# A change to a kernel

A Trainium2 kernel in raw Bass. Each change is traced through the code before it is run; then its result is given, and at the end why.

## The inputs

From the reference program:

~~~python
D_MODEL = 1024
BATCH = 1
SEQ = 256
DEPTH = 2
MEM_TOKENS = 256
GRID_W = 64
A_HEADS = 4
A_HEAD_DIM = D_MODEL // 8
A_WIDTH = A_HEADS * A_HEAD_DIM
A_CONV = 5
A_CHUNK = 128
B_HEADS = 8
B_HEAD_DIM = D_MODEL // 16
B_WIDTH = B_HEADS * B_HEAD_DIM
NA_ROWS = 8
NA_COLS = 16
C_HEADS = 8
C_HEAD_DIM = D_MODEL // 16
C_WIDTH = C_HEADS * 2 * C_HEAD_DIM
Q_BLOCK = 128
X_HEADS = 4
X_HEAD_DIM = D_MODEL // X_HEADS
FFN_HIDDEN = -(-8 * D_MODEL // (3 * 256)) * 256
ROPE_THETA = 10000.0
LN_EPS = 1e-5
DEEPNORM_ALPHA = (2 * DEPTH) ** 0.25
DEEPNORM_BETA = (8 * DEPTH) ** -0.25
N_EVEN = (DEPTH + 1) // 2
N_ODD = DEPTH // 2
EVEN_IN = 4 * A_WIDTH + 4 * A_HEADS + 3 * B_WIDTH
STATE_NEG = -1e30
CTX_LEN = 256
HEAD_DIM = 64
GROUP_W = D_MODEL // 4
N_HEADS = GROUP_W // HEAD_DIM
N_KV_HEADS = N_HEADS // 2
GQ = N_HEADS // N_KV_HEADS
KV_W = N_KV_HEADS * HEAD_DIM
IN_W = 5 * GROUP_W + 2 * (GROUP_W + 2 * KV_W)
SHORT_CONV = 3
CONF_CONV = 31
WINDOW = 128
N_EXPERTS = 16
EPS = 1e-6
def setup_inputs(seed=0):
    out = dict(first_inputs(seed))
    for name, value in second_inputs(seed + 1).items():
        if name != "x":
            out[name + "_2"] = value
    return out
def setup_inputs(seed=0):
    import zlib
    import numpy as np
    out = dict(_drawn_inputs(seed))
    spreads = {}
    factors = {'even_rpb': 8.0,
     'odd_lambda': 7.376,
     'odd_subln_g': 7.491,
     'ada_b_2': 3.68,
     'norm1_g_2': 8.0,
     'norm2_g_2': 45.183,
     'conv_b_b_2': 64.0,
     'conv_ln_g_2': 200.0,
     'conv_ln_b_2': 200.0,
     'sink_2': 8.0,
     'q_norm_g_2': 189.024,
     'k_norm_g_2': 64.0,
     'final_g_2': 200.0,
     'conv_b_w_2': 3.478}
    for name, (base, spread) in spreads.items():
        noise = np.random.default_rng([zlib.crc32(name.encode()), seed]).standard_normal(out[name].shape)
        drawn = base * np.exp(spread * noise) if base else spread * noise
        out[name] = __import__('jax').numpy.asarray(drawn.astype(out[name].dtype))
    for name, factor in factors.items():
        out[name] = (out[name] * factor).astype(out[name].dtype)
    return out
~~~

## The kernel

This version passes the check below. Parts that the changes do not touch are left out, as marked.

~~~python
import math
from contextlib import ExitStack
import numpy as np
import concourse.bass as bass
from concourse import mybir
F32 = mybir.dt.float32
F32R = mybir.dt.float32r
ALU = mybir.AluOpType
ACT = mybir.ActivationFunctionType
AX = mybir.AxisListType
P = 128
D = 1024
KC = D // P
# ... lines 14 to 31 left out
NE = 16
# ... lines 33 to 48 left out
for _name, _n in (("ident", 128), ("rot32", 128), ("rot16", 128), ("blk64", 128), ("ones", 128), ("cos1", 256),
# ... lines 50 to 54 left out
EVENTS = ("const_in", "ident_in", "cols_in", "gate_b_in", "gate_w_in", "sink_in", "x_in", "mem_in", "ctx_in", "nab_in", "ln_row_in", "final_row_in", "xT", "proj",
# ... lines 56 to 58 left out
          "mods_rows", "mods", "diag", "gates_bc", "u_in", "uconv", "u_norm", "yb", "xhat", "hT", "hT_odd", "aff_exp", "w_hi", "w_lo", "xT_hi", "y_hi", "y_lo", "h_full", "h_hi", "gate_w_hi",
          "aff", "top", "out_dma", "ab_in", "logit_max", "router_in", "u_in2", "uvar", "ssq2", "short", "ssq_act", "spread", "folded", "x2_half", "xr", "routed", "mean_sq", "diag_read", "sel")
# ... lines 61 to 86 left out
    for layer in range(DEPTH):
# ... lines 88 to 107 left out
    for layer in range(DEPTH):
# ... lines 109 to 123 left out
    def mark(self, kind, key, n=1):
        self.count[kind] = self.count.get(kind, 0) + n
        assert (kind, key) not in self.seen, (kind, key)
# ... lines 127 to 129 left out
def build(nc, w, out, table, stop=None):
# ... lines 131 to 137 left out
    for key, _ in units:
        unit_at[key] = n
        count = 1 if key[0] != "experts" else len(moe_units(key[1])) * (NE // experts_per_group(key[1]))
# ... lines 141 to 145 left out
    with ExitStack() as ctx:
# ... lines 147 to 157 left out
        router = sb("router", [P, DEPTH, KC, NE])
# ... lines 159 to 169 left out
        aff = sb("aff", [P, T2, 2, 32])
        posT = sb("posT", [P, T2, 2, 32])
        bank = [ctx.enter_context(nc.psum_tensor(f"bank{i}", [P, 512], F32)) for i in range(8)]
        def aff_of(seqs):
            return aff[:, :, 0:seqs, 0:NE].rearrange("p t s e -> p s t e")
        def con(name):
            at, n = CONSTS[name]
            return const[:, at:at + n]
# ... lines 178 to 186 left out
        ident = con("ident")
# ... lines 188 to 220 left out
        o_ssq, o_var, o_std, o_rstd = (aff[:, :, 0, C_HEADS * i:C_HEADS * i + C_HEADS] for i in range(4))
# ... lines 222 to 235 left out
        scT = con("mlmask")[:, 0:256].rearrange("p (c s) -> p c s", c=KC)
        mods_rows = [con("mlmask")[:, 256:768], con("sel4")]
        mods_all = con("mlmask")[:, 768:960].rearrange("p (l k s) -> p l k s", l=DEPTH, k=48)
        diag = area(2048, KC, P)
# ... lines 240 to 243 left out
        row16 = sb("row16", [P, 16])
        col8 = sb("col8", [P, KC])
        bias_e = sb("bias_e", [P, 2, NE])
        spread = area(6144, 4, KC, 16)
        shifted = area(6656, 2, KC, NE)
        sel = con("cos1").rearrange("p (s m) -> p s m", s=2)
        scaled = con("sin1").rearrange("p (s c e) -> p s c e", s=2, c=KC)
        diag_2 = area(1024, KC, P)
# ... lines 252 to 268 left out
        S = {k: sem(k) for k in EVENTS}
# ... lines 270 to 277 left out
        dve_step = sem("dve_step")
        act_step = sem("act_step")
        pool_step = sem("pool_step")
        def signal(kind, key, n=1):
            marks.mark(kind, key, n)
            return S[kind], n
        def after(kind, key):
            return S[kind], marks.value(kind, key)
# ... lines 286 to 315 left out
        def full(key):
            b, n = fills[key]
            return bank_full[b], n
# ... lines 319 to 341 left out
        def block2_units(layer):
            us = []
            for s in range(2 if layer == 0 else 1):
                for kind in range(2):
                    for h in range(N_HEADS):
                        kv = h // 2
                        tok = [0, SEQ] if s == 0 else [SEQ]
                        us.append(unit(f"mix{layer}", len(us), [half(qk, 4 * kind + h % 2, kv, SEQ * s)],
# ... lines 350 to 352 left out
                                       keys=256 * len(tok), size=1024, bias=con("winmask").rearrange("p (t k) -> p t k", t=2)
# ... lines 354 to 367 left out
        def _(pe):
# ... lines 369 to 512 left out
            def to_T(key, rows, tiles):
                for t in tiles:
                    for h in range(2):
                        b = dense_bank(key + (t, h))
                        for c in range(4):
                            mm = pe.transpose(b[:, P * c:P * c + P], rows(t)[:, (4 * h + c) * P:(4 * h + c + 1) * P], ident)
# ... lines 519 to 535 left out
            def turn(u):
                pe.wait_ge(*after("probs", u["key"]))
                pr = probs_of(u)
                for part in range(u["keys"] // 256):
                    key = ("pT",) + u["key"] + (part,)
                    b = open_bank(key, (6, 1)[part])
                    for kb in range(2):
                        for t in range(2):
                            mm = pe.transpose(b[:, 256 * kb + P * t:256 * kb + P * t + P],
                                              pr[:, t, (2 * part + kb) * P:(2 * part + kb + 1) * P], ident)
# ... lines 546 to 591 left out
            for kind in range(2):
                for d in range(2):
                    for t in range(2):
                        at = 4 * (4 * kind + 2 * d + t)
                        mm = pe.transpose(g[:, at:at + 4], g_max[:, 2 * kind + d, t * P:t * P + P], ident[0:4, 0:4])
            mm.then_inc(bank_full[7], 1)
            def mlstm_scores(h):
                b = open_bank(("cb", h), 6)
                for d in range(2):
                    mm = pe.matmul(b[:, 256 * d:256 * d + 256], con("sel4")[0:4, P * h:P * h + P], g_c[:, d, :],
# ... lines 602 to 636 left out
            def norm_T(i):
                for t in range(T2):
                    for h in range(2):
                        pe.wait_ge(*after("x_ready" if h else "x_half", (i, t)))
                        b = side_bank(("xT", i, t, h))
                        for c in range(4):
                            mm = pe.transpose(b[:, P * c:P * c + P], x[:, t, (4 * h + c) * P:(4 * h + c + 1) * P], ident)
# ... lines 644 to 661 left out
            def ada_T(l, g):
                pe.wait_ge(*after("mods_rows", (l, g)))
                b = open_bank(("modsT", l, g), 4)
                for q in range(4):
                    mm = pe.transpose(b[:, P * q:P * q + P], mods_rows[g % 2][:, P * q:P * q + P], ident)
                mm.then_inc(*filled_now(("modsT", l, g)))
            second_halves(("even_out",))
            for layer in range(DEPTH):
                if layer == 1:
                    pe.wait_ge(*after("xT", (2, T2 - 1, 1)))
                    for b in range(4):
                        project_T(("odd_in", b), x_parts)
                        for j in range(2):
# ... lines 675 to 677 left out
                            pe.matmul(r[:, :], con("rot32"), raw.rearrange("p a b -> p (a b)"), start=True, stop=True)\
# ... lines 679 to 699 left out
                    def turn_o(t):
                        for g in range(2):
                            pe.wait_ge(*after("oT", ("o_norm", g, t)))
                            b = dense_bank(("oT", g, t))
                            for h in range(4):
                                mm = pe.transpose(b[:, P * h:P * h + P], o_rows[:, t, 512 * g + P * h:512 * g + P * h + P], ident)
# ... lines 706 to 737 left out
                    elif i >= 3:
                        pe.wait_ge(*after("oT", (f"mem{layer}", 1)))
                        next(first)
                attend(mem_units(layer), behind=behind_head)
                pe.wait_ge(*after("oT", (f"mem{layer}", X_HEADS - 1)))
                second_halves(("mem_o", layer))
                norm_T(n0 + 1)
                pe.wait_ge(*after("xT", (n0 + 1, T2 - 1, 1)))
                for b in range(-(-FFN // UN)):
                    width = min(UN, FFN - b * UN)
                    project_T(("gate", layer, b), x_parts, width)
                    project_T(("up", layer, b), x_parts, width)
                    if b < 4:
                        ada_rows(layer, 1 + b // 2, b % 2)
                    if b in (0, 2):
                        ada_T(layer, b // 2)
                ada_T(layer, 2)
                def hidden_ready(c):
                    if c % 2 == 0:
                        pe.wait_ge(*after("hid", (layer, c // 2)))
                if layer == DEPTH - 1:
                    project_rows(("down", layer, 0), hid_T, FC, ready=hidden_ready)
                    for t in (2, 3):
                        pe.wait_ge(*after("xhat", (0, 0, t)))
                    for j in range(4):
                        b = open_bank(("hc", j), 4 + j)
                        for c in (2 * j, 2 * j + 1):
                            for t in (2, 3):
                                at = 256 * (c % 2) + P * (t - 2)
                                mm = pe.transpose(b[:, at:at + P], ctx_hat(t)[:, c // 2, P * (c % 2):P * (c % 2) + P], ident)
                        mm.then_inc(*filled_now(("hc", j)))
                    project_rows(("down", layer, 1), hid_T, FC)
                else:
                    out_proj(("down", layer), FC, hid_T, hidden_ready)
                if layer == 0:
                    norm_T(n0 + 2)
            if stop:
                return
            for layer in range(DEPTH):
                seqs = 2 if layer == 0 else 1
                n_tok = SEQ * seqs
                tiles = range(2 * seqs)
                def gate_rows_of(kind):
                    for s in range(seqs):
# ... lines 782 to 788 stand in the diff
                    pe.wait_ge(*after("sel", 0))
                    for s in range(seqs):
                        pe.wait_ge(*after("diag", (layer, 1, s)))
                        for h in range(2):
                            mm = pe.matmul(banks[h][:, :], sel[:, s] if seqs == 2 else con("ones"),
                                           diag_2[:, 4 * h:4 * h + 4, :].rearrange("p a b -> p (a b)"), start=(s == 0), stop=(s == seqs - 1))
                            if s == seqs - 1:
                                mm.then_inc(*filled_now(("gbc", layer, 1, h)))
                        if s < seqs - 1:
                            mm.then_inc(*signal("diag_read", layer))
                def chunk_half(name, b, wb, at, s, first):
                    for c in range(KC):
                        mm = pe.matmul(b[:, SEQ * s:SEQ * s + SEQ], wb(c)[:, at:at + P], xT[:, c, SEQ * s:SEQ * s + SEQ],
                                       start=(first and c == 0), stop=(not first and c == KC - 1))
                    return mm
                if layer == 0:
                    wb0 = w_block(("in2", layer, "b"))
                    early = [(name, at, dense_bank(("c", layer, name))) for name, at in CHUNKS.items() if name[0] == "b"]
                    pe.wait_ge(*after("hT_odd", "ctx"))
                    for name, at, b in early:
                        chunk_half(name, b, wb0, at - IN2_BLOCKS[0][1], 1, True)
                    for t in range(T2):
                        pe.wait_ge(*after("xhat", (layer, 0, t)))
                    for j in range(4):
                        b = open_bank(("h", layer, 0, j), 4 + j)
                        for c in (2 * j, 2 * j + 1):
                            for t in range(T2):
                                mm = pe.transpose(b[:, 256 * (c % 2) + P * t:256 * (c % 2) + P * t + P], xhat[:, t, P * c:P * c + P], ident)
                        mm.then_inc(*filled_now(("h", layer, 0, j)))
                    pe.wait_ge(*after("hT", (layer, 0, 2)))
                    pe.wait_ge(*after("hT_odd", (layer, 0, 3)))
                    for name, at, b in early:
                        chunk_half(name, b, wb0, at - IN2_BLOCKS[0][1], 0, False)\
                            .then_inc(bank_full[fills[("c", layer, name)][0]], 1)
                        last_fill[0] = full(("c", layer, name))
                else:
                    for t in range(4):
                        pe.wait_ge(*after("xhat", (layer, 0, t)))
                    for c in range(KC):
                        b = dense_bank(("h", layer, 0, c))
                        for t in range(4):
                            mm = pe.transpose(b[:, P * t:P * t + P], xhat[:, t, P * c:P * c + P], ident)
                        mm.then_inc(*filled_now(("h", layer, 0, c)))
# ... lines 832 to 853 left out
                def square_sums2(names):
                    for name in names:
# ... lines 856 to 859 left out
                        pe.matmul(b[:, 0:n], con("blk64"), sq[:, i, 0:n], start=True, stop=True).then_inc(*filled_now(("qss", layer, name)))
                def rotations(names):
                    for name in names:
                        pe.wait_ge(*(after("proj", ("qk", layer, name)) if name[0] == "c" else after("rms", ("qk", layer, name))))
                        b = open_bank(("rot2", layer, name), 6 + int(name[2]))
                        pe.matmul(b[:, 0:SEQ], con("rot16"), qk[:, QK_AT[name], 0:SEQ], start=True, stop=True)\
                          .then_inc(*filled_now(("rot2", layer, name)))
                def turn_conv():
                    for c in range(2):
                        pe.wait_ge(*after("uconv", (layer, c)))
                    for tp in range(seqs):
                        b = open_bank(("u", layer, tp), 4 + tp)
                        for t in range(2):
                            for c in range(2):
                                mm = pe.transpose(b[:, 256 * t + P * c:256 * t + P * c + P],
                                                  sig[:, c, (2 * tp + t) * P:(2 * tp + t + 1) * P], ident)
                        mm.then_inc(*filled_now(("u", layer, tp)))
                for blk, n0, n1 in IN2_BLOCKS:
                    wb = wb0 if (layer, blk) == (0, "b") else w_block(("in2", layer, blk))
                    if blk in "dc":
# ... lines 880 to 888 left out
                        if blk == "d":
# ... lines 890 to 892 left out
                            for j in range(2):
                                for s in range(seqs):
                                    at = KC * (2 * j + s)
                                    mm = pe.matmul(b[:, at:at + KC], spread[:, 2 * j + s].rearrange("p c r -> p (c r)"), col8[:, :], start=True, stop=True)
                            for s in range(seqs):
                                at = 4 * KC + NE * s
                                mm = pe.matmul(b[:, at:at + NE], con("ones"), shifted[:, s, 0, :], start=True, stop=True)
# ... lines 900 to 910 left out
                for c in range(2):
                    b = dense_bank(("ub", layer, c))
                    for t in tiles:
                        mm = pe.transpose(b[:, P * t:P * t + P], u_rows[:, t, P * c:P * c + P], ident)
# ... lines 915 to 924 left out
                def turn_rows(k):
# ... lines 926 to 928 left out
                    for c in range(4):
                        mm = pe.transpose(b[:, P * c:P * c + P], x[:, t, 512 * nb + P * c:512 * nb + P * c + P], ident)
                    mm.then_inc(*filled_now(("xr", layer, k)))
                def route(k):
                    nb, t = divmod(k, n_half)
                    pe.wait_ge(*after("xr", (layer, k)))
                    for c in range(4):
                        mm = pe.matmul(logits[:, NE * t:NE * t + NE], turned_rows(k)[:, c, :], scaled[:, t // 2, 4 * nb + c, :],
# ... lines 937 to 956 left out
                pe.wait_ge(*after("aff", layer))
                R = 32 * (seqs - 1) + NE
                b = dense_bank(("affT", layer))
                for t in range(T2):
                    mm = pe.transpose(b[0:R, P * t:P * t + P], aff[:, t].rearrange("p s e -> p (s e)")[:, 0:R], ident)
# ... lines 962 to 965 left out
                for t in range(T2):
                    mm = pe.transpose(b[:, 64 * t:64 * t + R], picked[0:R, P * t:P * t + P], ident[0:R, 0:R])
# ... lines 968 to 1008 left out
                def group(i, before=True, more=True):
# ... lines 1010 to 1013 left out
                    for t in tiles:
                        mm = pe.transpose(bank[4][:, P * t:P * t + P], moe_pick_g[:, t, :], ident)
# ... lines 1016 to 1021 left out
                    for nb in range(2):
                        for q in range(4):
                            mm = pe.transpose(bank[4 + nb][:, P * q:P * q + P], moe_h[:, 512 * nb + P * q:512 * nb + P * q + P], ident)
# ... lines 1025 to 1029 left out
                with pe.Fori(1, NE // G - 1) as i:
                    group(i)
                group(NE // G - 1, more=False)
                scatter(NE // G - 1)
        @block.sync
        def _(sp):
# ... lines 1036 to 1049 left out
            for key, view in units:
# ... lines 1051 to 1054 left out
                if key[0] == "experts":
                    layer = key[1]
                    m, G, order = M[layer], experts_per_group(layer), moe_units(layer)
                    U, groups, homes = len(order), NE // G, first_homes(layer)
# ... lines 1059 to 1101 left out
        def _(pool):
# ... lines 1103 to 1105 left out
            pool.dma_start(router[:, :, :, :].rearrange("p l c e -> p (l c) e"), w["router_w_2"].rearrange("l (c p) e -> p (l c) e", p=P))\
                .then_inc(*signal("router_in", 0, 16))
            def norm_rows_in(i):
                if i == 0:
                    pool.wait_ge(*after("oT", ("na", B_HEADS - 1)))
                else:
                    for t in range(T2):
                        pool.wait_ge(*after("x_ready", (i - 1, t)))
                for k, name in enumerate(("ln_g", "ln_b")):
                    pool.dma_start(ln_row[:, k, :], w[name][i // 3, i % 3].partition_broadcast(P))\
                        .then_inc(*signal("ln_row_in", (i, k), 16))
            def place_of(*key):
                return place[unit_at[key]] + HI_SLOTS - 1
            at = {place_of("even_out", 0, 0): 0, place_of("mem_q", 0, 0, 0): 1, place_of("gate", 0, 0, 0): 2,
                  place_of("odd_in", 0, 0): 3, place_of("mem_q", 1, 0, 0): 4, place_of("gate", 1, 0, 0): 5}
            yields = {place[unit_at[("gate", l, 0, 0)]] + 1: ("x_ready", (3 * l + 1, T2 - 1)) for l in range(DEPTH)}
            yields.update({place[unit_at[("down", l, 0, 0)]] + 1: ("hid", (l, FC // 2 - 1)) for l in range(DEPTH)})
            yields[place[unit_at[("odd_in", 0, 0)]] + 1] = ("x_ready", (2, T2 - 1))
            for i, u in enumerate(split_units):
                if i in yields:
                    pool.wait_ge(*after(*yields[i]))
                kc, n = units[u][1].shape[1:]
                whole, lo = (r[:, slot_of(u)[0], 0:kc, 0:n] for r in (ring, ring_r))
                pool.wait_ge(*after("w_hi", u))
                for c in range(kc):
                    pool.tensor_tensor(lo[:, c], whole[:, c], hi_of(u)[:, c, 0:n], ALU.subtract).then_inc(*signal("w_lo", (u, c)))
                if i == HI_SLOTS:
                    for r in range(ROWS):
                        pool.dma_start(nab[64 * (r % 2):64 * (r % 2) + 64, r // 2, :, :].rearrange("p h (i k) -> p h i k", k=GRID_W),
                                       w["rpb_windows"][:, :, ROWS - 1 - r:2 * ROWS - 1 - r, :]).then_inc(*signal("nab_in", r, 16))
                if i in at:
                    norm_rows_in(at[i])
                if i == place_of("gate", 0, 0, 0):
                    pool.dma_start(lam_raw.rearrange("p a b -> p (a b)"), w["odd_lambda"][0].rearrange("a b -> (a b)").partition_broadcast(P))\
                        .then_inc(*signal("lam_in", 0, 16))
            if stop:
                return
            for t in range(T2):
                pool.wait_ge(*after("x_ready", (5, t)))
            steps = [0]
            def link(ins):
                steps[0] += 1
                ins.then_inc(pool_step, 1)
# ... lines 1149 to 1158 stand in the diff
            for s in range(2):
                ins = pool.memset(slots[:, s, :, s, :], 1.0)
            ins.then_inc(*signal("sel", 0))
            pool.wait_ge(*after("router_in", 0))
            for layer in range(DEPTH):
                seqs = 2 if layer == 0 else 1
                pool.wait_ge(*after("mods", layer))
                gate_diag(layer, 0, seqs)
                for j, v in enumerate((gain[:, 1], shift(layer, 1))):
                    for s in range(seqs):
                        ins = pool.tensor_tensor(spread[:, 2 * j + s], v[:, :, s:s + 1].to_broadcast([P, KC, 16]),
                                                 row16[:, :].unsqueeze(1).to_broadcast([P, KC, 16]), ALU.mult)
                for s in range(seqs):
                    pool.tensor_tensor(scaled[:, s], router[:, layer, :, :], gain[:, 1, :, s:s + 1].to_broadcast([P, KC, NE]), ALU.mult)
                    ins = pool.tensor_tensor(shifted[:, s], router[:, layer, :, :], shift(layer, 1)[:, :, s:s + 1].to_broadcast([P, KC, NE]), ALU.mult)
                for n in (4, 2, 1):
                    link(ins)
                    ins = pool.tensor_tensor(shifted[:, 0:seqs, 0:n, :], shifted[:, 0:seqs, 0:n, :], shifted[:, 0:seqs, n:2 * n, :], ALU.add)
                ins.then_inc(*signal("spread", layer))
                if layer == 1:
                    pool.wait_ge(*after("x2", (0, 1, 3)))
                    pool.dma_start(g_row[:, 1, :], w["final_g_2"].partition_broadcast(P)).then_inc(*signal("final_row_in", 0, 16))
                for i in range(2):
                    b, c = (y_lo[:, j, 0:SEQ * seqs].rearrange("p (s k) -> p s k", k=SEQ) for j in (i, 2 + i))
                    z = z_pad[:, i, 0:seqs]
                    at = 6 * layer + i
                    pool.wait_ge(*after("ab_in", (layer, 5)))
                    tmp = xT[:, i, 0:SEQ * seqs].rearrange("p (s k) -> p s k", k=SEQ)
                    link(pool.tensor_tensor(z[:, :, 1:1 + SEQ], z[:, :, 1:1 + SEQ], c, ALU.mult))
                    link(pool.tensor_scalar(c, z[:, :, 0:SEQ], col("conv_a", at), None, ALU.mult))
                    for j in (1, 2):
                        link(pool.tensor_scalar(tmp, z[:, :, j:j + SEQ], col("conv_a", at + 2 * j), None, ALU.mult))
                        link(pool.tensor_tensor(c, c, tmp, ALU.add))
                    link(pool.tensor_tensor(b, b, c, ALU.mult))
                pool.sem_inc(*signal("short", layer))
                pool.wait_ge(*after("oT", block2_units(layer)[-1]["key"]))
                gate_diag(layer, 1, seqs)
        @block.scalar
        def _(act):
            steps = [0]
            def link(ins):
                steps[0] += 1
                ins.then_inc(act_step, 1)
                act.wait_ge(act_step, steps[0])
# ... lines 1203 to 1493 left out
            for layer in range(DEPTH):
# ... lines 1495 to 1497 left out
                def gate_rows():
                    for s in range(seqs):
                        for h in range(2):
                            evac(("gbc", layer, 0, s, h), g_row[:, s, 512 * h:512 * h + 512])
                    done("gates_bc", (layer, 0))
                def gate_slots():
                    for t in tiles:
                        act.wait_ge(*after("x2", (layer, 0, t)))
                    for h in range(2):
                        evac(("gbc", layer, 1, h), g_slot[:, 512 * h:512 * h + 512])
# ... lines 1508 to 1569 left out
                link(act.activation(bias_e[:, 0:seqs, :].rearrange("p s e -> p (s e)"), bank_of(key)[:, at:at + NE * seqs], ACT.Copy))
# ... lines 1571 to 1617 left out
                act.activation(small[:, 0, 15:16], con("ones")[:, 0:1], ACT.Exp)
# ... lines 1619 to 1622 left out
                with act.Fori(0, NE // G) as i:
# ... lines 1624 to 1637 left out
        def _(dve):
            steps = [0]
            def link(ins):
                steps[0] += 1
                ins.then_inc(dve_step, 1)
                dve.wait_ge(dve_step, steps[0])
# ... lines 1644 to 1647 left out
            def ada_T(l, g):
# ... lines 1649 to 1652 left out
                bias = cols[:, at:at + 16].rearrange("p (j q) -> p j q", j=4).unsqueeze(3).to_broadcast([P, 4, 4, 2])
                dst = mods_all[:, l, 16 * g:16 * g + 16, :].rearrange("p (j q) s -> p j q s", j=4)
                link(dve.tensor_tensor(dst, src, bias, ALU.add))
# ... lines 1656 to 1660 left out
            def modulation(layer):
                for kind, name in enumerate(("n1", "n2")):
                    sc = mods_all[:, layer, 24 * kind + 8:24 * kind + 16, :]
                    n = col(name, 8 * layer, 8).unsqueeze(2).to_broadcast([P, KC, 2])
                    ins = dve.scalar_tensor_tensor(gain[:, kind], sc, 1.0, n, ALU.add, ALU.mult)
                link(ins)
                done("mods", layer)
            def residual_norm(i, key):
                def add_up(nb, t):
# ... lines 1670 to 1672 left out
                    link(dve.scalar_tensor_tensor(b, xs, ALPHA, b, ALU.mult, ALU.add))
# ... lines 1674 to 1676 left out
                for t in range(T2):
                    add_up(1, t)
                    link(dve.bn_aggr(mv[:, t, :], stats[:, t, :, :].rearrange("p a b -> p (a b)")))
                    dve.tensor_scalar(mv[:, t, 1:2], mv[:, t, 1:2], LN_EPS, None, ALU.add).then_inc(*signal("var", (i, t)))
# ... lines 1681 to 1689 left out
                    for nb in range(2):
                        dve.wait_ge(dve_step, centred[nb])
                        k = key + (nb, "out", t)
                        dve.scalar_tensor_tensor(x[:, t, 512 * nb:512 * nb + 512], bank_of(k)[:, :], rstd[:, t:t + 1],
                                                 ln_row[:, 1, 512 * nb:512 * nb + 512], ALU.mult, ALU.add)\
# ... lines 1695 to 1709 left out
            def maxima(u):
# ... lines 1711 to 1714 left out
                for part in range(parts):
# ... lines 1716 to 1719 left out
                    if u["bias"] is not None:
                        n = u["bias"].shape[2]
                        link(dve.scalar_tensor_tensor(pr[:, ts, 0:n], src[:, :, 0:n], u["scale"], u["bias"][:, ts, :], ALU.mult, ALU.add))
# ... lines 1723 to 1726 left out
                    link(dve.tensor_reduce(small[:, m, 6:8][:, ts], src, AX.X, ALU.max))
# ... lines 1728 to 1735 left out
            def normalise(u):
                m, pr = u["n"] % 2, probs_of(u)
                dve.wait_ge(*after("probs_exp", u["key"]))
                if u["sink"] is not None:
                    link(dve.tensor_tensor(small[:, m, 2:4], small[:, m, 2:4], small[:, m, 4:6], ALU.add))
# ... lines 1741 to 1771 left out
            def gates():
                dve.wait_ge(*after("gate_b_in", 0))
                dve.wait_ge(*after("xT", ("mem", T2 - 1, 1)))
                for kind, dst in ((0, g_in), (1, g_forget)):
                    dve.wait_ge(*full(("gates", kind)))
                    src = bank_of(("gates", kind))[0:4, :].rearrange("p (d k) -> p d k", d=2)
                    for d in range(2):
                        ins = dve.tensor_scalar(dst[:, d, :], src[:, d, :], gate_b[:, 2 * kind + d:2 * kind + d + 1], None, ALU.add)
# ... lines 1780 to 1783 left out
                dve.tensor_scalar(g_tmp, g_tmp, 1.0, None, ALU.add).then_inc(*signal("gate_ln1", 0))
# ... lines 1785 to 1788 left out
                for d in range(2):
                    ins = dve.tensor_tensor_scan(along(g_tmp, d), g_one[:, :], along(g_forget, d), 0.0, ALU.mult, ALU.add)
# ... lines 1791 to 1809 left out
            for c in range(8):
                dve.wait_ge(*after("proj", ("even_in", c // 4, "out", c // 2 % 2)))
                link(dve.tensor_scalar(qkT[:, c, :], qk_pad[:, c, 0:SEQ], col("conv", c), None, ALU.mult))
                for j in range(1, A_CONV):
                    ins = dve.scalar_tensor_tensor(qkT[:, c, :], qk_pad[:, c, j:j + SEQ], col("conv", 8 * j + c), qkT[:, c, :],
                                                   ALU.mult, ALU.add)
# ... lines 1816 to 1820 left out
            mlmask = con("mlmask").rearrange("p (d t k) -> p d t k", d=2, t=2)
            def decays(h):
# ... lines 1823 to 1825 left out
                for d in range(2):
                    cb = bank_of(("cb", h))[:, 256 * d:256 * d + 256].unsqueeze(1).to_broadcast([P, 2, SEQ])
                    ins = dve.tensor_tensor(decay[h % 2][:, d], cb, mlmask[:, d], ALU.add)
# ... lines 1829 to 1831 left out
            def mixes(h):
# ... lines 1833 to 1855 left out
                for t in range(2):
                    ins = dve.scalar_tensor_tensor(pr[:, t, :], decay[h % 2][:, 1, t, :], small[:, m, 10 + t:11 + t], pr[:, t, :],
                                                   ALU.mult, ALU.add)
# ... lines 1859 to 1862 left out
            for h in range(A_HEADS):
# ... lines 1864 to 1866 left out
                if h == 0:
                    dve.wait_ge(*after("nab_in", ROWS - 1))
                    keep = con("namask").unsqueeze(1).to_broadcast([P, T2 * B_HEADS * ROWS, GRID_W])
                    nab_rows = nab.rearrange("p t h (i k) -> p (t h i) k", k=GRID_W)
                    link(dve.tensor_tensor(nab_rows, nab_rows, keep, ALU.add))
# ... lines 1872 to 1877 left out
            for layer in range(DEPTH):
                n0 = 3 * layer
                if layer == 1:
# ... lines 1881 to 1889 left out
                    link(dve.tensor_scalar(lam[:, 5:6], lam[:, 4:5], -LAM_INIT, None, ALU.add))
                    link(dve.tensor_scalar(lam[:, 6:7], col("subln"), 1.0 - LAM_INIT, None, ALU.mult))
                    for i in range(8):
                        dst = (qT if i < 4 else kT)[:, 2 * (i % 4):2 * (i % 4) + 2, :]
                        own, turned_by = (bank_of(k)[:, :].rearrange("p (a b) -> p a b", a=2) for k in (("odd_in", i // 2, "out", i % 2), ("rot", i)))
                        cos, sin = (con(k).unsqueeze(1).to_broadcast([P, 2, SEQ]) for k in ("cos1", "sin1"))
# ... lines 1896 to 1901 left out
                        link(dve.tensor_tensor(dst, turned_by, rcos, ALU.add))
                        drop(("rot", i))
                        done("rope_out", i)
                    def diff_maxima(u):
                        m = u["n"] % 2
                        for k in range(2):
                            key = ("s",) + u["key"] + (k,)
                            dve.wait_ge(*full(key))
                            link(dve.tensor_reduce(small[:, m, 12 + 2 * k:14 + 2 * k],
                                                   bank_of(key)[:, :].rearrange("p (t k) -> p t k", t=2), AX.X, ALU.max))
                        link(dve.tensor_scalar(small[:, m, 0:4], small[:, m, 12:16], -u["scale"], None, ALU.mult))
                        done("nmax", u["key"])
                    def diff_normalise(u):
# ... lines 1915 to 1921 left out
                        for t in range(2):
                            ins = dve.scalar_tensor_tensor(diff_probs(u, 0)[:, t, :], diff_probs(u, 1)[:, t, :], small[:, m, 10 + t:11 + t],
                                                           diff_probs(u, 0)[:, t, :], ALU.mult, ALU.add)
# ... lines 1925 to 1935 left out
                            at = P * (i - 2)
                            link(dve.tensor_copy(o_rows[:, :, at:at + P], bank_of(key)[:, 0:SEQ].rearrange("p (t d) -> p t d", t=T2)))
                            drop(key)
                            done("oT", ("o_rows", i - 2))
                    dve.wait_ge(*after("ssq", C_HEADS - 1))
                    dve.tensor_scalar(o_var, o_ssq, 1.0 / P, LN_EPS, ALU.mult, ALU.add).then_inc(*signal("var", "diff"))
                    dve.wait_ge(*after("rstd", "diff"))
                    link(dve.reciprocal(o_rstd, o_std))
                    for t in range(T2):
                        for g in range(2):
                            rows = o_rows[:, t, 512 * g:512 * g + 512].rearrange("p (h d) -> p h d", h=4)
                            dve.tensor_tensor(rows, rows, o_rstd[:, t, 4 * g:4 * g + 4].unsqueeze(2).to_broadcast([P, 4, P]), ALU.mult)\
                               .then_inc(*signal("oT", ("o_norm", g, t)))
                    for t in range(T2):
                        for g in range(2):
                            dve.wait_ge(*after("y_hi", (g, t)))
                            at = (slice(None), slice(4 * g, 4 * g + 4), slice(P * t, P * t + P))
                            key = ("oT", g, t)
                            link(dve.scalar_tensor_tensor(y1_lo[at], bank_of(key)[:, :].rearrange("p (a b) -> p a b", a=4), lam[:, 6:7], x_hi[at],
                                                          ALU.mult, ALU.subtract))
                            drop(key)
                            done("y_lo", (g, t))
                    residual_norm(n0, ("odd_out",))
                norm_T(n0)
                attend(mem_units(layer))
                residual_norm(n0 + 1, ("mem_o", layer))
                norm_T(n0 + 1)
                for k in range(FC // 2):
                    key = ("up", layer, k // 2, "out", k % 2)
                    dve.wait_ge(*after("silu", (layer, k)))
                    dve.wait_ge(*full(key))
                    link(dve.tensor_tensor(bank_of(key)[:, :], bank_of(key)[:, :], hsilu[:, k % 2, :], ALU.mult))
                    done("h_full", (layer, k))
                    if key == last_out[key[:-2]]:
                        for i in range(k // 2 * 2, k + 1):
                            dve.wait_ge(*after("h_hi", (layer, i)))
                            hi = hT_hi[0][:, 2 * i:2 * i + 2] if i < 8 else hT_hi[1][:, 2 * i - 16:2 * i - 14]
                            mine = ("up", layer, i // 2, "out", i % 2)
                            link(dve.tensor_tensor(hT_lo[:, 2 * i:2 * i + 2], bank_of(mine)[:, :].rearrange("p (a b) -> p a b", a=2), hi,
                                                   ALU.subtract))
                            drop(mine)
                            done("hid", (layer, i))
                        if k // 2 in (0, 2):
# ... lines 1979 to 1984 stand in the diff
                        rows = x[:, t, :].rearrange("p (c k) -> p c k", c=4)
                        ins = dve.scalar_tensor_tensor(ctx_hat(t), rows, 1.0, rows, ALU.mult, ALU.mult, accum_out=mv[:, t, 0:1])
                    link(ins)
                    dve.tensor_scalar(mv[:, 2:4, 1], mv[:, 2:4, 0], 1.0 / D, EPS, ALU.mult, ALU.add).then_inc(*signal("ssq2", "ctx"))
                    dve.wait_ge(*after("rstd", "ctx"))
                    link(dve.reciprocal(rstd[:, 2:4], std[:, 2:4]))
                    for t in (2, 3):
                        dve.tensor_scalar(ctx_hat(t), x[:, t, :].rearrange("p (c k) -> p c k", c=4), rstd[:, t:t + 1], None, ALU.mult)\
                           .then_inc(*signal("xhat", (0, 0, t)))
                    for j in range(4):
                        key = ("hc", j)
                        dve.wait_ge(*full(key))
                        for c in (2 * j, 2 * j + 1):
                            ins = dve.tensor_scalar(xT[:, c, SEQ:2 * SEQ], bank_of(key)[:, 256 * (c % 2):256 * (c % 2) + 256], gain[:, 0, c, 1:2],
                                                    shift(0, 0)[:, c, 1:2], ALU.mult, ALU.add)
                        link(ins)
                        drop(key)
                    done("hT_odd", "ctx")
                residual_norm(n0 + 2, ("down", layer))
                if layer == 0:
                    norm_T(n0 + 2)
            if stop:
                return
            def hidden_T(layer, kind, ns):
                for c in range(1, KC, 2):
                    key = ("h", layer, kind, c)
                    dve.wait_ge(*full(key))
                    for s in range(ns):
                        span = slice(SEQ * s, SEQ * s + SEQ)
                        ins = dve.tensor_scalar(xT[:, c, span], bank_of(key)[:, span], gain[:, kind, c, s:s + 1],
                                                shift(layer, kind)[:, c, s:s + 1], ALU.mult, ALU.add)
                    link(ins)
                    drop(key)
                    done("hT_odd", (layer, kind, c))
            def norm_rows(layer, kind, ts):
                for t in ts:
                    if t not in scalar_tiles(layer, kind, ts):
                        ins = dve.scalar_tensor_tensor(xhat[:, t, :], x[:, t, :], 1.0, x[:, t, :], ALU.mult, ALU.mult,
                                                       accum_out=mv[:, t, 0:1])
                link(ins)
                dve.wait_ge(*after("ssq_act", (layer, kind)))
                dve.tensor_scalar(mv[:, 0:len(ts), 1], mv[:, 0:len(ts), 0], 1.0 / D, EPS, ALU.mult, ALU.add)\
                   .then_inc(*signal("ssq2", (layer, kind)))
                dve.wait_ge(*after("rstd", ("n2", layer, kind) if layer != "final" else "final"))
                link(dve.reciprocal(rstd[:, 0:len(ts)], std[:, 0:len(ts)]))
                if layer != "final":
# ... lines 2031 to 2039 stand in the diff
                seqs = 2 if layer == 0 else 1
                n_tok = SEQ * seqs
                tiles = range(2 * seqs)
                if layer:
                    modulation(layer)
                norm_rows(layer, 0, range(4 if layer else T2))
                if layer:
                    hidden_T(layer, 0, 2)
                else:
                    for j in (1, 3):
                        key = ("h", layer, 0, j)
                        dve.wait_ge(*full(key))
                        for c in (2 * j, 2 * j + 1):
                            ins = dve.tensor_scalar(xT[:, c, 0:SEQ], bank_of(key)[:, 256 * (c % 2):256 * (c % 2) + 256], gain[:, 0, c, 0:1],
                                                    shift(layer, 0)[:, c, 0:1], ALU.mult, ALU.add)
                        link(ins)
                        drop(key)
                        done("hT_odd", (layer, 0, j))
                dve.memset(z_pad[:, :, :, 0:1], 0.0)
                dve.memset(z_pad[:, :, :, SEQ + 1:SEQ + 2], 0.0)
                dve.memset(u_pad[:, :, :, 0:PAD_B], 0.0)
                link(dve.memset(u_pad[:, :, :, SEQ + PAD_B:SEQ + 2 * PAD_B], 0.0))
                done("zero", ("z", layer))
                for i in range(2):
                    dve.wait_ge(*after("u_in", (layer, "v", i)))
                    dve.wait_ge(*after("u_in", (layer, "g", i)))
                    a, b = (v[:, i, 0:n_tok].rearrange("p (s k) -> p s k", k=SEQ) for v in (sig, sq))
                    link(dve.tensor_tensor(u_pad[:, i, 0:seqs, PAD_B:PAD_B + SEQ], a, b, ALU.mult))
                    done("u_in2", (layer, i))
                for i in range(2):
                    y = sig[:, i, 0:n_tok].rearrange("p (s k) -> p s k", k=SEQ)
                    at = 62 * layer + i
                    link(dve.tensor_scalar(y, u_pad[:, i, 0:seqs, 0:SEQ], col("conv_b", at), col("conv_bb", 2 * layer + i), ALU.mult, ALU.add))
                    for j in range(1, CONV_B):
                        link(dve.scalar_tensor_tensor(y, u_pad[:, i, 0:seqs, j:j + SEQ], col("conv_b", at + 2 * j), y, ALU.mult, ALU.add))
                    done("uconv", (layer, i))
                def rotate(names):
                    for name in names:
                        v = qk[:, QK_AT[name], 0:SEQ]
                        key = ("rot2", layer, name)
                        dve.wait_ge(*full(key))
                        dve.tensor_tensor(rtmp[:, 0, :], bank_of(key)[:, 0:SEQ], con("sin2"), ALU.mult)
                        link(dve.tensor_tensor(v, v, con("cos2"), ALU.mult))
                        drop(key)
                        link(dve.tensor_tensor(v, v, rtmp[:, 0, :], ALU.add))
                        done("rope_out", ("qk", layer, name))
                dve.wait_ge(*full(("gbc", layer, 0, seqs - 1, 1)))
                for names, others in ((("dq0", "dq1"), ("cq0", "cq1")), (("dk0",), ("ck0",))):
                    for i, name in enumerate(names):
# ... lines 2089 to 2091 left out
                        link(dve.tensor_scalar(qvar[:, i, 0:n], bank_of(key)[:, 0:n], 1.0 / HD, EPS, ALU.mult, ALU.add))
# ... lines 2093 to 2109 left out
                dve.tensor_scalar(mv[:, 0:len(tiles), 1], mv[:, 0:len(tiles), 1], EPS, None, ALU.add).then_inc(*signal("uvar", layer))
# ... lines 2111 to 2126 left out
                def root_of(t):
                    dve.tensor_scalar(mv[:, t, 1:2], mv[:, t, 0:1], 1.0 / D, EPS, ALU.mult, ALU.add).then_inc(*signal("mean_sq", (layer, t)))
# ... lines 2129 to 2134 left out
                for k in range(2 * L):
# ... lines 2136 to 2141 left out
                    link(dve.tensor_tensor(xs, xs, btmp[:, k % 2, :], ALU.add))
# ... lines 2143 to 2156 left out
                wide = [P, seqs, T2, NE]
                key = ("logits", layer)
                dve.wait_ge(*full(key))
                lg = bank_of(key)[:, 0:NE * L].rearrange("p (s t e) -> p s t e", s=seqs, t=T2)
                roots = rstd[:, 0:L].rearrange("p (s t) -> p s t", s=seqs).unsqueeze(3).to_broadcast(wide)
# ... lines 2162 to 2164 left out
                link(dve.tensor_tensor(aff_of(seqs), aff_of(seqs), bias_e[:, 0:seqs, :].unsqueeze(2).to_broadcast(wide), ALU.add))
                link(dve.tensor_reduce(peak, aff_of(seqs), AX.X, ALU.max))
                link(dve.tensor_tensor(aff_of(seqs), aff_of(seqs), peak.unsqueeze(3).to_broadcast(wide), ALU.subtract))
                done("logit_max", layer)
                dve.wait_ge(*after("aff_exp", layer))
                link(dve.tensor_reduce(peak, aff_of(seqs), AX.X, ALU.add))
                link(dve.reciprocal(total, peak))
                dve.tensor_tensor(aff_of(seqs), aff_of(seqs), total.unsqueeze(3).to_broadcast(wide), ALU.mult)\
                   .then_inc(*signal("aff", layer))
                R = 32 * (seqs - 1) + NE
# ... lines 2175 to 2184 left out
                link(dve.tensor_tensor_scan(affT[0:R, :], ones_row[0:R, :], left[0:R, :], 0.0, ALU.mult, ALU.add))
# ... lines 2186 to 2195 left out
                def picks(i):
                    for s in range(seqs):
                        ts = slice(2 * s, 2 * s + 2)
                        full4 = [P, 2, G, CAP]
                        pos = posT[:, :, s, bass.ds(i * G, G)].unsqueeze(3).to_broadcast(full4)
                        gts = aff[:, :, s, bass.ds(i * G, G)].unsqueeze(3).to_broadcast(full4)
                        it = con("iota").unsqueeze(1).unsqueeze(1).to_broadcast(full4)
# ... lines 2203 to 2208 left out
                def rows_in(i):
                    for h in range(2):
                        dve.wait_ge(m["xg_full"], 2 * i + h + 1)
                        for s in range(seqs):
# ... lines 2213 to 2215 left out
                            a, b = (moe_mods[:, j, 4 * h:4 * h + 4, s:s + 1].unsqueeze(3).to_broadcast(shape) for j in range(2))
                            dve.tensor_tensor(tmp, src, a, ALU.mult).then_inc(m["one2"], 1)
                            dve.wait_ge(m["one2"], 2 * seqs * i + seqs * h + s + 1)
                            ins = dve.tensor_tensor(dst, tmp, b, ALU.add)
# ... lines 2220 to 2225 left out
                def sums(i, last=False):
                    for n in range(n_sum):
                        xs = x[:, n // 2, 512 * (n % 2):512 * (n % 2) + 512]
                        dve.wait_ge(m["sum_full"], n_sum * i + n + 1)
                        dve.tensor_tensor(xs, xs, bank[6 + n % 2][:, :], ALU.add).then_inc(m["sum_free"], 1)
# ... lines 2231 to 2252 left out
                with dve.Fori(1, NE // G - 1) as i:
                    group(i)
                group(NE // G - 1, more=False)
                sums(NE // G - 1, last=True)
# ... lines 2257 to 2262 left out
def consts():
# ... lines 2264 to 2268 left out
    put("ident", np.eye(P, dtype=np.float32))
# ... lines 2270 to 2276 left out
    put("ones", np.ones((P, P), np.float32))
# ... lines 2278 to 2336 left out
~~~

## The check

Each version is built for the chip and then run in the instruction-level simulator with its race detector on. The run must end, and the outputs must be finite and agree with the reference within bounds. A version can fail by a data race, a semaphore race, a deadlock, NaN or inf, wrong values, a read of memory that it has not written, or a refusal by the build. The simulator fills memory that was never written with NaN and refuses most reads of bytes that still belong to an earlier tile.

## Change 1, to the kernel above

~~~diff
--- before.py
+++ after.py
@@ -782,7 +782,7 @@
                         pe.wait_ge(*after("diag", (layer, kind, s)))
                         for h in range(2):
                             b = dense_bank(("gbc", layer, kind, s, h))
-                            pe.matmul(b[:, :], con("ones"), diag[:, 4 * h:4 * h + 4, :].rearrange("p a b -> p (a b)"),
+                            pe.matmul(b[:, :], con("ones"), (diag, diag_2)[s][:, 4 * h:4 * h + 4, :].rearrange("p a b -> p (a b)"),
                                       start=True, stop=True).then_inc(*filled_now(("gbc", layer, kind, s, h)))
                 def gate_slots():
                     banks = [dense_bank(("gbc", layer, 1, h)) for h in range(2)]
@@ -1149,10 +1149,10 @@
                 pool.wait_ge(pool_step, steps[0])
             def gate_diag(layer, kind, seqs):
                 for s in range(seqs):
-                    if s:
-                        pool.wait_ge(*(after("diag_read", layer) if kind else full(("gbc", layer, 0, 0, 1))))
+                    if s and kind:
+                        pool.wait_ge(*after("diag_read", layer))
                     g = mods_all[:, layer, 16 + 24 * kind:24 + 24 * kind, s:s + 1].to_broadcast([P, KC, P])
-                    pool.tensor_tensor(diag_2 if kind else diag, ident.unsqueeze(1).to_broadcast([P, KC, P]), g, ALU.mult)\
+                    pool.tensor_tensor(diag_2 if kind or s else diag, ident.unsqueeze(1).to_broadcast([P, KC, P]), g, ALU.mult)\
                         .then_inc(*signal("diag", (layer, kind, s)))
             link(pool.memset(sel, 0.0))
             slots = sel.rearrange("p s (e q k) -> p s e q k", e=2, q=2)
@@ -1979,6 +1979,9 @@
                             ada_T(layer, k // 4)
                 ada_T(layer, 2)
                 if layer == DEPTH - 1:
+                    link(dve.memset(aff[:, :, :, NE:], 0.0))
+                    link(dve.tensor_reduce(row16[:, :], ident.rearrange("p (r c) -> p r c", c=KC), AX.X, ALU.add))
+                    link(dve.tensor_reduce(col8[:, :], ident.rearrange("p (r c) -> p c r", c=KC), AX.X, ALU.add))
                     modulation(0)
                     dve.wait_ge(*after("ctx_in", 0))
                     for t in (2, 3):
@@ -2031,9 +2034,6 @@
                     for t in ts:
                         dve.tensor_scalar(xhat[:, t, :], x[:, t, :], rstd[:, t:t + 1], None, ALU.mult)\
                            .then_inc(*signal("xhat", (layer, kind, t)))
-            link(dve.memset(aff[:, :, :, NE:], 0.0))
-            link(dve.tensor_reduce(row16[:, :], ident.rearrange("p (r c) -> p r c", c=KC), AX.X, ALU.add))
-            link(dve.tensor_reduce(col8[:, :], ident.rearrange("p (r c) -> p c r", c=KC), AX.X, ALU.add))
             dve.wait_ge(*after("x_ready", (5, 1)))
             dve.wait_ge(*after("sink_in", 0))
             for layer in range(DEPTH):
~~~

### Trace

1. The diff, hunk by hunk.
   - PE, `gate_rows_of`: the moving operand becomes `(diag, diag_2)[s][...]`, the banks and `filled_now` keys being unchanged.
   - Pool, `gate_diag`: the wait on `full(("gbc", layer, 0, 0, 1))` for kind 0, s=1 goes. The output becomes `diag_2 if kind or s else diag`. The `diag` increments stay.
   - DVE, the `layer == DEPTH - 1` branch: the `aff` tail memset and the reductions into `row16` and `col8` now stand before `modulation(0)`.
   - DVE, after `norm_rows`: the same three instructions are removed.

2. Shapes and indices. `diag = area(2048, KC, P)` and `diag_2 = area(1024, KC, P)` each cover 8·128 = 1024 elements per partition, ranges 2048..3071 and 1024..2047, which are disjoint. `seqs` is 2 in layer 0 and 1 in layer 1, so `(diag, diag_2)[s]` only meets s = 0 or 1. The slice `4*h:4*h+4` gives a 512-wide operand, one bank. PE may read SBUF and Pool may write it; no operand is in PSUM for Pool.

3. Layer 0, kind 0, by hand. Pool writes `diag` and raises `diag` to 1, then writes `diag_2` and raises it to 2. PE waits `after("diag", (layer, kind, s))` and reads `diag` for s=0, `diag_2` for s=1. Does the missing wait let Pool overwrite unread data? The removed wait kept s=1 from overwriting `diag` while PE read s=0. The two trips now have different buffers, so the hazard it guarded is gone. `signal` marks in the same order, so the values 1 and 2 are unchanged.

4. Pool's next write of `diag_2` is `gate_diag(0, 1, 2)`. Can it overwrite what PE still reads for kind 0, s=1? Pool first waits `after("oT", block2_units(layer)[-1]["key"])`. DVE waits `full(("gbc", layer, 0, seqs - 1, 1))` before the query and key normalisation, and that is the matmul reading the second half of `diag_2`. The last attention unit depends on those q/k values. The Trainium skill says MATMULs complete in program order, so the s=1, h=0 read is over too. In kind 1, s=1 still waits `diag_read`, since the condition is `if s and kind`.

5. Layer 1, kind 0, writes only `diag`. Its last reader was PE's layer 0, s=0 trip, finished long before `after("mods", 1)`. That mark follows layer 0's mixture on DVE, because `modulation(layer)` runs at the head of the second trip. Layer 1, kind 1, writes `diag_2` after its own `oT` wait, and nobody reads it for kind 0 in that layer.

6. The removed wait may have ordered other Pool accesses. After `gate_diag(0, 0, 2)`, Pool reads `row16` for `spread`. Previously DVE wrote `row16` after `modulation(0)`, so `mods` alone did not cover it. The old wait on the filled bank could cover it through PE's dependency on `xhat`. With the wait gone, is the read of `row16` unordered? Hunk three moves the reduction ahead of `modulation(0)`. Each reduction is inside `link`, which increments `dve_step` and waits for completion. `modulation(0)` then ends in `link(ins)` and `done("mods", layer)`. Pool's `pool.wait_ge(*after("mods", layer))` therefore follows the write of `row16`. The two hunks fit together.

7. `col8` is read by PE as the moving operand of the `spread` matmuls. Those consume `spread`, which Pool produces after `mods`, so `col8` is also older than the read. Both tensors are separate `sb` allocations, and `ident` is constant and already used by PE transposes.

8. The memset covers `aff[:, :, :, 16:32]`. `o_ssq`, `o_var`, `o_std`, `o_rstd` lie in columns 0..7, 8..15, 16..23, 24..31 of slot 0. Does the earlier memset destroy live `o_std` or `o_rstd`? ACT writes `o_std` before `rstd, "diff"`, which DVE waits on. DVE reads `o_rstd` in the row scalings that raise `oT, ("o_norm", g, t)`. PE waits on those signals, transposes, and DVE later waits `y_hi` made from the turned banks. All of that precedes `norm_T(n0)`, the mem attention and the feed-forward of layer 1. The memset comes after `ada_T(layer, 2)` in the same trip, so these values are dead and their accesses ordered.

9. Nothing printed writes `aff` columns 16..31 between the new place and the router. `aff_of` stops at column `NE`, so the zeros survive until PE transposes rows up to R = 48 in layer 0. The first `mv` use after the move is unaffected.

10. Other Pool writes also start earlier: `spread`, `scaled`, `shifted`. `scaled` is the `sin1` table, whose rope readers on DVE were finished before `x_ready` of norm 5, which Pool waits for both tiles. PE reads none of these before `spread`. In layer 1 Pool writes the same areas right after `mods`, while `norm_rows` runs, with no bank wait for kind 0, which fits these areas being free at that point of a layer.

11. The remaining question is whether `area(1024..2047)` holds something live in layer 0 when Pool now writes it. Earlier Pool first wrote it after attention. Block-one contents are read by PE's down products, and `x_ready (5, t)` for both tiles follows their banks; the `hc` transposes precede the second down half too. Aliases from block two in that range are declared in lines left out, so they cannot be excluded here. No printed line declares one.

12. Could the earlier write cause a cycle? Pool loses a wait and gains none; DVE's moved instructions wait only on their own `dve_step`. No new wait edge exists, so no new deadlock can be formed.

13. Weighing: the riskiest new access is the early write of `diag_2`, with its later overwrite closed by the `oT` wait and the start bounded by `x_ready (5, t)`. The `row16` ordering is closed by the move before `modulation(0)`. A hidden alias in the area is the only open risk, and it could show as a race. The forecast is a pass.

Verdict before the run: it passes the check (chance of passing: 77 in 100).

### Result

The version passed the check. It also gave the right result on a Trainium2 chip.

## Why change 1 passed

A near version failed with a data race:

~~~text
RaceCondition: Single-core race (core 0)
READ(row16) without proper synchronization with prior op WRITE(row16) which is DVE instruction #608, but this READ is only synchronized with DVE instructions through #606.
Prior Instruction I-15913 : DVE TensorReduce wait:S[dve_step]>=447 out=[dt.float32@row16_set:[[16, 128], [1, 16]]] in=[dt.float32@const_set:[[3808, 128], [8, 16], [1, 8]]] op=AluOpType.add axis=AxisListType.X  update:S[dve_step]++1
Current Instruction I-11763 :  PL TensorTensor out=[dt.float32@arena_set+6144:[[15488, 128], [1, 128]]] in=[dt.float32@gain_set+16:[[32, 128], [2, 8], [0, 16]], dt.float32@row16_set:[[16, 128], [0, 8], [1, 16]]] op=AluOpType.mult 
~~~

From that version to this one:

~~~diff
--- before.py
+++ after.py
@@ -1980,4 +1980,7 @@
                 ada_T(layer, 2)
                 if layer == DEPTH - 1:
+                    link(dve.memset(aff[:, :, :, NE:], 0.0))
+                    link(dve.tensor_reduce(row16[:, :], ident.rearrange("p (r c) -> p r c", c=KC), AX.X, ALU.add))
+                    link(dve.tensor_reduce(col8[:, :], ident.rearrange("p (r c) -> p c r", c=KC), AX.X, ALU.add))
                     modulation(0)
                     dve.wait_ge(*after("ctx_in", 0))
@@ -2032,7 +2035,4 @@
                         dve.tensor_scalar(xhat[:, t, :], x[:, t, :], rstd[:, t:t + 1], None, ALU.mult)\
                            .then_inc(*signal("xhat", (layer, kind, t)))
-            link(dve.memset(aff[:, :, :, NE:], 0.0))
-            link(dve.tensor_reduce(row16[:, :], ident.rearrange("p (r c) -> p r c", c=KC), AX.X, ALU.add))
-            link(dve.tensor_reduce(col8[:, :], ident.rearrange("p (r c) -> p c r", c=KC), AX.X, ALU.add))
             dve.wait_ge(*after("x_ready", (5, 1)))
             dve.wait_ge(*after("sink_in", 0))
~~~

The change removes Pool's wait on `full(("gbc", layer, 0, 0, 1))` for the second diagonal. The diagonals are safe without it: s=1 no longer overwrites `diag` but writes `diag_2`, and `(diag, diag_2)[s]` reads the matching buffer.

That wait likely also held Pool back until DVE had written `row16`, through PE's wait on `xhat`; where PE calls `gate_rows_of` is left out.

Without it, what orders Pool's first read of `row16` behind DVE is `after("mods", layer)` and the earlier waits on `x_ready` for index 5. DVE's work for all of these marks precedes the old place of the reductions. In the near version the reductions stood after `modulation(0)` and the whole layer loop. The message shows this: the `row16` write is DVE #608, while the Pool read is synchronized only through #606.

Here the linked reduction stands before `modulation(0)`, which ends in `link(ins)` and `done("mods", layer)`. The mark that Pool already waits for therefore also covers `row16`. The deciding rule, from the code and the message, is that a wait covers only work completed before its increment.

The early memset is safe for `o_std` and `o_rstd` too: their uses end before layer 1's output product.

The trace in hindsight. The forecast was right. Step 6 decided it: it asked what else the removed wait ordered and closed `row16` through the reduction's place before `modulation(0)`; the near version's message confirms that hazard.

The recounts hold: `diag_2` spans 1024..2047 and `diag` 2048..3071, the memset covers columns 16..31, and R is 48.

The old protection in step 6 rests on the left-out call of `gate_rows_of`. Step 9 on `aff` writers, step 10 on PE's reads before `spread`, and step 11 on aliases also rest on left-out lines. The pass shows no race or wrong value from these in the simulator, and the chip run gave the right result. Step 13 ranks `diag_2` as riskiest, though the run-proven hazard was `row16`.

To carry over. When a buffer split makes a cross-engine wait unnecessary, check which other reads after it relied on that wait, and whether a remaining wait follows each producer's completed write.
